# Warm-up matmuls in the start phase and their ordering against the early projection products that share a PSUM bank

A Trainium2 kernel in Tile, reviewed for correctness before it was run.

## The reference

~~~python
import math
import jax, jax.numpy as jnp
from jax import lax
import numpy as np
D_MODEL = 1024
BATCH = 1
SEQ = 512
DEPTH = 1
ATT_PATTERNS = ((128, 1), (512, 4), (2048, 16))
ATT_GROUPS = len(ATT_PATTERNS)
ATT_HEADS = 8
ATT_HEAD_DIM = 64
ATT_WIDTH = ATT_HEADS * ATT_HEAD_DIM
ATT_BLOCK = 128
RWKV_WIDTH = D_MODEL
RWKV_HEAD_DIM = 64
RWKV_HEADS = RWKV_WIDTH // RWKV_HEAD_DIM
DECAY_LORA = 64
AAA_LORA = 64
GATE_LORA = 160
D_FF = 2816
CONV_WIDTH = 3
N_BRANCHES = 2
ATT_IN = ATT_GROUPS * 3 * ATT_WIDTH
RWKV_IN = 3 * RWKV_WIDTH + DECAY_LORA + AAA_LORA + GATE_LORA
GATE_IN = N_BRANCHES * D_MODEL
N_IN = ATT_IN + RWKV_IN + GATE_IN
RMS_EPS = 1e-6
GN_EPS = 64e-5
kernel_name = 'hybrid_dilated_attn_rwkv7_convffn_adaln'
def rms_norm(x, w):
    xf = x.astype(jnp.float32)
    y = xf * lax.rsqrt(jnp.mean(xf * xf, axis=-1, keepdims=True) + RMS_EPS)
    return (y * w).astype(x.dtype)
def dilated_window_attention(q, k, v, window, dilation):
    b, s, h, e = q.shape
    back = window // dilation
    sub_len = -(-s // dilation)
    n_blk = -(-sub_len // ATT_BLOCK)
    s_pad = n_blk * ATT_BLOCK * dilation
    def to_blocks(t):
        t = jnp.pad(t, ((0, 0), (0, s_pad - s), (0, 0), (0, 0)))
        return t.reshape(b, n_blk, ATT_BLOCK, dilation, h, e)
    def with_prev(t):
        prev = jnp.concatenate([jnp.zeros_like(t[:, :1]), t[:, :-1]], axis=1)
        return jnp.concatenate([prev, t], axis=2)
    qb = to_blocks(q)
    kc = with_prev(to_blocks(k))
    vc = with_prev(to_blocks(v))
    scores = jnp.einsum('bnqrhe,bnkrhe->bnrhqk', qb, kc).astype(jnp.float32) * (e ** -0.5)
    qi = jnp.arange(ATT_BLOCK)[:, None]
    kj = jnp.arange(2 * ATT_BLOCK)[None, :]
    dist = qi + ATT_BLOCK - kj
    kpos = jnp.arange(n_blk)[:, None] * ATT_BLOCK + kj - ATT_BLOCK
    valid = ((dist >= 0) & (dist <= back))[None] & (kpos >= 0)[:, None, :]
    scores = jnp.where(valid[None, :, None, None], scores, -jnp.inf)
    m = jnp.max(scores, axis=-1, keepdims=True)
    p = jnp.exp(scores - m)
    den = jnp.sum(p, axis=-1)
    num = jnp.einsum('bnrhqk,bnkrhe->bnqrhe', p, vc.astype(jnp.float32))
    den_q = jnp.transpose(den, (0, 1, 4, 2, 3))
    out = (num / den_q[..., None]).reshape(b, s_pad, h, e)[:, :s]
    lse = (jnp.transpose(m[..., 0], (0, 1, 4, 2, 3)) + jnp.log(den_q)).reshape(b, s_pad, h)[:, :s]
    return out, lse
def attention_mixer(z):
    b, s, _ = z.shape
    qkv = z.reshape(b, s, ATT_GROUPS, 3, ATT_HEADS, ATT_HEAD_DIM)
    outs, lses = [], []
    for g, (window, dilation) in enumerate(ATT_PATTERNS):
        o, l = dilated_window_attention(qkv[:, :, g, 0], qkv[:, :, g, 1], qkv[:, :, g, 2], window, dilation)
        outs.append(o)
        lses.append(l)
    wts = jax.nn.softmax(jnp.stack(lses), axis=0)
    out = jnp.sum(wts[..., None] * jnp.stack(outs), axis=0)
    return out.reshape(b, s, ATT_WIDTH).astype(z.dtype)
def rwkv7_mixer(z, mu, w0, w2, a0, a2, g2, k_k, k_a, r_k, lnx_w, lnx_b):
    f32 = jnp.float32
    b, s, _ = z.shape
    z_prev = jnp.pad(z, ((0, 0), (1, 0), (0, 0)))[:, :s]
    z = z + (z_prev - z) * mu
    c = RWKV_WIDTH
    r, k, v, w_low, a_low, g_low = jnp.split(
        z, [c, 2 * c, 3 * c, 3 * c + DECAY_LORA, 3 * c + DECAY_LORA + AAA_LORA], axis=-1)
    w_log = -jax.nn.softplus(-(w0 + jnp.tanh(w_low) @ w2).astype(f32)) - 0.5
    decay = jnp.exp(-jnp.exp(w_log))
    a = jax.nn.sigmoid((a0 + a_low @ a2).astype(f32))
    g = jax.nn.sigmoid(g_low) @ g2
    k_mod = k.astype(f32) * (1.0 + (a - 1.0) * k_a)
    def heads(t):
        return t.astype(f32).reshape(b, s, RWKV_HEADS, RWKV_HEAD_DIM)
    kk = heads(k * k_k)
    kk = kk / jnp.maximum(jnp.sqrt(jnp.sum(kk * kk, axis=-1, keepdims=True)), 1e-12)
    r_h, k_h, v_h, w_h, a_h = heads(r), heads(k_mod), heads(v), heads(decay), heads(a)
    def step(state, inp):
        r_t, w_t, k_t, v_t, aa_t, bb_t = inp
        sa = jnp.einsum('bhvk,bhk->bhv', state, aa_t)
        state = state * w_t[:, :, None, :] + sa[..., None] * bb_t[:, :, None, :] + v_t[..., None] * k_t[:, :, None, :]
        return state, jnp.einsum('bhvk,bhk->bhv', state, r_t)
    tm = lambda t: jnp.swapaxes(t, 0, 1)
    state0 = jnp.zeros((b, RWKV_HEADS, RWKV_HEAD_DIM, RWKV_HEAD_DIM), f32)
    _, y = lax.scan(step, state0, (tm(r_h), tm(w_h), tm(k_h), tm(v_h), tm(-kk), tm(kk * a_h)))
    y = tm(y)
    mean = jnp.mean(y, axis=-1, keepdims=True)
    var = jnp.mean(jnp.square(y - mean), axis=-1, keepdims=True)
    y = ((y - mean) * lax.rsqrt(var + GN_EPS)).reshape(b, s, c) * lnx_w + lnx_b
    bonus = (jnp.sum(r_h * k_h * r_k, axis=-1, keepdims=True) * v_h).reshape(b, s, c)
    return ((y + bonus) * g).astype(z.dtype)
def conv_ffn(h, w_up, conv_w, conv_b, w_down):
    s = h.shape[1]
    u = h @ w_up
    up = jnp.pad(u, ((0, 0), (CONV_WIDTH - 1, 0), (0, 0)))
    u = conv_b + sum(conv_w[j] * up[:, j:j + s] for j in range(CONV_WIDTH))
    gate, val = jnp.split(u, 2, axis=-1)
    return (jax.nn.silu(gate) * val) @ w_down
def setup_inputs(seed: int = 0) -> dict:
    key = jax.random.key(seed)
    ks = iter(jax.random.split(key, 32))
    f32 = jnp.float32
    L, D, C = DEPTH, D_MODEL, RWKV_WIDTH
    def nrm(shape, scale):
        return jax.random.normal(next(ks), shape, f32) * scale
    ramp = (jnp.arange(C, dtype=f32) / (C - 1)) ** 0.85
    inputs = {}
    inputs['x'] = nrm((BATCH, SEQ, D), 1.0)
    inputs['c'] = nrm((BATCH, D), 1.0)
    inputs['w_ada'] = nrm((L, D, 6 * D), 0.3 * D ** -0.5)
    inputs['b_ada'] = nrm((L, 6 * D), 0.02)
    inputs['norm1_w'] = 1.0 + nrm((L, D), 0.05)
    inputs['w_in'] = nrm((L, D, N_IN), D ** -0.5)
    inputs['b_gate'] = nrm((L, GATE_IN), 0.1)
    inputs['mu_shift'] = jax.random.uniform(next(ks), (L, RWKV_IN), f32)
    inputs['w0'] = -6.5 + 5.0 * ramp + nrm((L, C), 0.1)
    inputs['w2'] = nrm((L, DECAY_LORA, C), 0.1 * DECAY_LORA ** -0.5)
    inputs['a0'] = nrm((L, C), 0.1)
    inputs['a2'] = nrm((L, AAA_LORA, C), AAA_LORA ** -0.5)
    inputs['g2'] = nrm((L, GATE_LORA, C), GATE_LORA ** -0.5)
    inputs['k_k'] = 0.85 + nrm((L, C), 0.05)
    inputs['k_a'] = 1.0 + nrm((L, C), 0.05)
    inputs['r_k'] = nrm((L, RWKV_HEADS, RWKV_HEAD_DIM), 0.1)
    inputs['lnx_w'] = 1.0 + nrm((L, C), 0.05)
    inputs['lnx_b'] = nrm((L, C), 0.02)
    inputs['w_att_out'] = nrm((L, ATT_WIDTH, D), ATT_WIDTH ** -0.5)
    inputs['w_rwkv_out'] = nrm((L, C, D), C ** -0.5)
    inputs['w_o'] = nrm((L, D, D), D ** -0.5)
    inputs['norm2_w'] = 1.0 + nrm((L, D), 0.05)
    inputs['w_up'] = nrm((L, D, 2 * D_FF), D ** -0.5)
    inputs['conv_w'] = nrm((L, CONV_WIDTH, 2 * D_FF), CONV_WIDTH ** -0.5)
    inputs['conv_b'] = nrm((L, 2 * D_FF), 0.02)
    inputs['w_down'] = nrm((L, D_FF, D), D_FF ** -0.5)
    inputs['norm_f_w'] = 1.0 + nrm((D,), 0.05)
    return inputs
def reference(x, c, w_ada, b_ada, norm1_w, w_in, b_gate, mu_shift, w0, w2, a0, a2, g2, k_k, k_a, r_k,
              lnx_w, lnx_b, w_att_out, w_rwkv_out, w_o, norm2_w, w_up, conv_w, conv_b, w_down, norm_f_w):
    for l in range(DEPTH):
        ada = (c @ w_ada[l] + b_ada[l])[:, None, :]
        sh1, sc1, gt1, sh2, sc2, gt2 = jnp.split(ada, 6, axis=-1)
        h = rms_norm(x, norm1_w[l]) * (1.0 + sc1) + sh1
        proj = h @ w_in[l]
        att_in, rwkv_in, gate_in = jnp.split(proj, [ATT_IN, ATT_IN + RWKV_IN], axis=-1)
        y_att = attention_mixer(att_in) @ w_att_out[l]
        y_rwkv = rwkv7_mixer(rwkv_in, mu_shift[l], w0[l], w2[l], a0[l], a2[l], g2[l], k_k[l], k_a[l],
                             r_k[l], lnx_w[l], lnx_b[l]) @ w_rwkv_out[l]
        g_att, g_rwkv = jnp.split(jax.nn.sigmoid(gate_in + b_gate[l]), N_BRANCHES, axis=-1)
        x = x + gt1 * ((g_att * y_att + g_rwkv * y_rwkv) @ w_o[l])
        h = rms_norm(x, norm2_w[l]) * (1.0 + sc2) + sh2
        x = x + gt2 * conv_ffn(h, w_up[l], conv_w[l], conv_b[l], w_down[l])
    return rms_norm(x, norm_f_w)
_drawn_inputs = setup_inputs
def setup_inputs(seed=0):
    import zlib
    import numpy as np
    out = dict(_drawn_inputs(seed))
    spreads = {}
    factors = {'b_ada': 3.007,
     'norm1_w': 5.862,
     'b_gate': 8.0,
     'w2': 64.0,
     'a0': 8.0,
     'k_k': 200.0,
     'k_a': 7.638,
     'lnx_w': 200.0,
     'lnx_b': 200.0,
     'norm2_w': 29.544,
     'conv_b': 64.0,
     'w0': 6.216}
    for name, (base, spread) in spreads.items():
        noise = np.random.default_rng([zlib.crc32(name.encode()), seed]).standard_normal(out[name].shape)
        drawn = base * np.exp(spread * noise) if base else spread * noise
        out[name] = __import__('jax').numpy.asarray(drawn.astype(out[name].dtype))
    for name, factor in factors.items():
        out[name] = (out[name] * factor).astype(out[name].dtype)
    return out
~~~

## The kernel before

This version deadlocked:

~~~text
DeadlockException: Deadlock detected!
Tile early_43_295 (needed by I-296, InstMatmult from kernel.py::118) is waiting for a slot of tag 'early3' of pool 'stps' (bufs=1); all of that tag's slots are held by warm_10_151.
Tile araw_90_551 (needed by I-552, InstDMACopy from kernel.py::416) is waiting for a slot of tag 'araw' of pool 'sx' (bufs=10); all of that tag's slots are held by araw_61_393, araw_63_403, araw_65_418, araw_68_430, araw_72_457, araw_74_464, araw_77_479, araw_80_493, araw_85_538, araw_88_544.
If the tiles on a line above must be live at the same time, raise bufs= for their tag or give some of them another tag.
  line 2100, in kernel: with _tile.TileContext(nc) as tc:
~~~

Parts that the change does not touch are left out, as marked.

~~~python
import heapq
import math
from contextlib import ExitStack
import concourse.bass as bass
import concourse.tile as tile
from concourse import mybir
from concourse._compat import with_exitstack
from concourse.masks import make_identity
F32 = mybir.dt.float32
F32R = mybir.dt.float32r
AF = mybir.ActivationFunctionType
ALU = mybir.AluOpType
AX = mybir.AxisListType
PSUM = bass.MemoryType.PSUM
DRAM = bass.MemoryType.DRAM
P = 128
S = 512
D = 1024
KD = D // P
NT = S // P
FF = 2816
NFF = FF // P
ATT_W = 512
ATT_IN = 4608
RW_IN = 3360
GATE0 = ATT_IN + RW_IN
C = 64
NCH = S // C
BIG = 1e30
RMS_EPS = 1e-6
GN_EPS = 64e-5
HALF_DECAY = 0.5 * math.exp(-0.5)
HN = 100
# ... lines 34 to 38 left out
class Plan:
    HOP = 0.2
# ... lines 41 to 97 left out
C_, E_, W_, V_, I_, M_, S_, U_ = 0.0, 1.0, 2.0, 200.0, 200.15, 220.0, 1.0, 10.0
class Late:
    pool = None
    def tile(self, *a, **kw):
        return self.pool.tile(*a, **kw)
class Layer:
# ... lines 104 to 138 left out
    def load_w(self, src, kt, n, pool=None, size=1024, **kw):
        raw = (pool or self.wp).tile([P, size], F32, name=self.n("raw"), **(dict(tag="raw", bufs=2) | kw))
# ... lines 141 to 143 left out
    def halves_w(self, kt, n, pool=None, tag="w", **kw):
        size = max(1024, kt * n)
        hl = []
        for x in ("hi", "lo"):
            t = (pool or self.wp).tile([P, size], F32R, tag=tag + x, name=self.n(tag + x), **kw)
# ... lines 149 to 158 left out
    def consts(self):
        nc, ctx, tc = self.nc, self.ctx, self.tc
        self.cp = cp = ctx.enter_context(tc.tile_pool(name="cp", bufs=1))
        self.dr = ctx.enter_context(tc.tile_pool(name="dr", bufs=1, space=DRAM))
        self.ident = cp.tile([P, P], F32, name="ident")
        make_identity(nc, self.ident)
        few = cp.tile([P, 8], F32, name="few")
# ... lines 166 to 168 left out
        self.cols = cp.tile([P, 4, P], F32, name="cols")
        self.col = {}
        self.mask = cp.tile([P, 2, P], F32, name="mask")
        self.cen = cp.tile([P, P], F32, name="cen")
        self.bones = cp.tile([P, P], F32R, name="bones")
# ... lines 174 to 195 left out
    def vec_cols(self, b, items, pool, psum, take, deps=(), marks=()):
# ... lines 197 to 207 left out
        def load():
            rows = d["rows"] = pool.tile([P, P], F32, name=f"rows{b}", tag=f"rows{b}")
# ... lines 210 to 223 left out
    def vec_rest(self, pool, psum, take, deps):
# ... lines 225 to 233 left out
        def scaled(name, m, a):
            s = self.col[name]
            o = cp.tile([P, s.shape[1]], F32, name=self.n(name))
# ... lines 237 to 251 left out
    def rstd_of(self, pool, ss, n):
        nc = self.nc
        v = pool.tile([P, 1], F32, tag="vv", name=self.n("vv"))
# ... lines 255 to 258 left out
        r = pool.tile([P, 1], F32, tag="rs", name=self.n("rs"))
        nc.gpsimd.tensor_tensor(r, v, self.mhalf, op=ALU.pow)
        return r
    def ada_rest(self):
# ... lines 263 to 265 left out
        for part, name in ((2, "gt1"), (3, "sh2"), (4, "sc2"), (5, "gt2")):
            d, prev = {}, None
            for k in range(KD):
                def load(k=k, d=d, part=part):
                    d["raw", k] = self.accp.tile([P, D], F32, tag="araw", name=self.n("araw"), bufs=2)
                    nc.sync.dma_start(d["raw", k], self.w_ada[0][k * P : (k + 1) * P, part * D : (part + 1) * D])
                def step(k=k, d=d):
                    raw, ck = d["raw", k], self.col["c"][:, k : k + 1]
                    if k == 0:
                        d["acc"] = self.accp.tile([P, D], F32, tag="acc", name=self.n("acc"), bufs=2)
# ... lines 276 to 283 left out
            if name in ("sh2", "sc2"):
                self.ada2[name] = self.cp.tile([P, KD], F32, name=name)
                def cols(d=d):
                    d["ps"] = self.aps.tile([P, 256], F32, tag="po", name=self.n("ada"), bufs=2)
# ... lines 288 to 294 left out
            else:
                self.ada2[name] = self.dr.tile([1, D], F32, name=name + "_d")
                def row(d=d, part=part):
                    d["row"] = self.accp.tile([1, D], F32, tag="row", name=self.n("row"), bufs=1)
                    nc.sync.dma_start(d["row"], self.b_ada[:, part * D : (part + 1) * D])
                t0 = pl.add("DMA", 0.3, row, [prev], W_ + self.bodies, take=("row",), lag=2.0, name="ada")
                for q in range(4):
                    def rows(q=q, d=d):
                        d["ps", q] = self.aps.tile([P, 256], F32, tag="po", name=self.n("ada"), bufs=2)
# ... lines 304 to 311 left out
        self.g2c = self.cp.tile([P, KD], F32, name="g2c")
# ... lines 313 to 315 left out
    def norm_T(self, xn, n, hi, lo, g, b, pool, psp):
        nc = self.nc
        for kq in range(0, KD, 4):
# ... lines 319 to 321 left out
            for k in range(kq, kq + 4):
                t = pool.tile([P, P], F32, tag="hf", name=self.n("hf"))
# ... lines 324 to 330 left out
    def begin(self):
        self.rw_ctx = ExitStack()
        one = ("wv v0 v12 o1 row qk00 qk10 qk01 qk11 qk02 qk12 t kk2 fb fk ein cs bk rk km sh l2 l2l gp0 gp1 inv xs mp g2 xo xy "
               "sq yts").split()
        two = "raw w mm sp acc ht wvraw attT sc sm pr pts pt po araw2 acc2 px k gg y ld psb".split()
        self.pl = Plan(**{x: 1 for x in one}, **{x: 2 for x in two}, uv=2, araw=10, ekraw=4)
        self.bodies = 0
        rp = self.rp = self.rw_ctx.enter_context(self.tc.tile_pool(name="rp", bufs=1, reuse_waits="tile"))
        self.mbd = [rp.tile([P, P], F32, name=f"mbd{i}") for i in range(4)]
        self.lw = rp.tile([P, S], F32R, name="lw")
        self.la = rp.tile([P, S], F32R, name="la")
        self.sg0h = rp.tile([P, S], F32R, name="sg0h")
        self.sg0l = rp.tile([P, S], F32R, name="sg0l")
        self.sg1 = rp.tile([96, S], F32R, name="sg1")
    def start(self):
        nc, tc, pl, cp = self.nc, self.tc, self.pl, self.cp
        self.hhi = self.hp.tile([P, KD, S], F32R, name="hhi")
        self.hlo = self.hp.tile([P, KD, S], F32R, name="hlo")
        es = self.att_ctx = ExitStack()
        self.ek = es.enter_context(tc.tile_pool(name="ek", bufs=1, reuse_waits="tile"))
        self.ap = es.enter_context(tc.tile_pool(name="ap", bufs=1, reuse_waits="tile"))
        self.wk = es.enter_context(tc.tile_pool(name="awk", bufs=2, reuse_waits="tile"))
        self.aps, self.accp, self.awl = [Late() for _ in range(3)]
        first, self.acc_ctx = ExitStack(), ExitStack()
        sx = first.enter_context(tc.tile_pool(name="sx", bufs=1, side="right", reuse_waits="tile"))
        sp = first.enter_context(tc.tile_pool(name="stps", bufs=1, space=PSUM, reuse_waits="tile"))
        psp = lambda s, tag="sp", bufs=2: sp.tile([P, 512], F32, tag=tag, name=self.n(s), bufs=bufs)
        D_ = lambda us, fn, deps=(), prio=W_, **kw: pl.add("DMA", us, fn, deps, prio, marks=("start",), **kw)
# ... lines 359 to 370 left out
        for i in range(56):
            t = pe(2.05 if i == 0 else 0.45 if i < 8 else 0.23, warm, [t], 50.0, name="warm")
        xt, ready = {}, []
        for i in range(NT):
            s = {}
            def load(i=i):
                xt[i] = sx.tile([P, D], F32, name=f"xt{i}")
                nc.sync.dma_start(xt[i], self.x[0][i * P : (i + 1) * P, :])
            def square(i=i, s=s):
                s["ss"] = sx.tile([P, 1], F32, tag="ss", name=self.n("ss"), bufs=4)
                jk = self.hlo[:, 2 * i : 2 * i + 2, :].rearrange("p k s -> p (k s)")
                nc.scalar.activation(jk, xt[i], AF.Square, accum_out=s["ss"])
            def var(s=s):
                s["v"] = sx.tile([P, 1], F32, tag="vv", name=self.n("vv"), bufs=4)
                nc.vector.tensor_scalar(s["v"], s["ss"], 1.0 / D, RMS_EPS, op0=ALU.mult, op1=ALU.add)
            def root(s=s):
                s["r"] = sx.tile([P, 1], F32, tag="rs", name=self.n("rs"), bufs=4)
# ... lines 388 to 400 left out
        self.g1c, self.sh1 = [cp.tile([P, KD], F32, name=x) for x in ("g1c", "sh1")]
# ... lines 402 to 404 left out
        def v_tiles():
            vd["w"] = [self.ek.tile([P, 2048], F32R, tag="wv" + x, name=self.n("wv"), bufs=1).rearrange(
                "p (k f) -> p k f", k=KD) for x in ("hi", "lo")]
        last, halves, summed = [{} for _ in range(4)], [], None
        STRAIGHT, PARTS = [(6, 7), (), (), ()], [(0, 2), (2, 4), (4, 6), (6, 8)]
        for c, (c0, c1) in enumerate(PARTS):
            a, n = {}, (c1 - c0) * P
            prev, straight = None, []
            for k in range(KD):
                def load(k=k, a=a, c0=c0, n=n):
                    a[k] = sx.tile([P, 512], F32, tag="araw", name=self.n("araw"), bufs=10)[:, : 2 * n]
# ... lines 416 to 418 left out
                def step(k=k, a=a, n=n):
                    ck = self.col["c"][:, k : k + 1]
                    if k == 0:
                        a["acc"] = sx.tile([P, 512], F32, tag="acc", name=self.n("acc"), bufs=2)[:, : 2 * n]
# ... lines 423 to 450 left out
            gs = dve(0.4, biased, [summed], 0.5, give=("sp",), name="ada")
            nh = 2 if c == 0 else 1
            for k in range(c0, c1):
                done = []
                for hf in range(nh):
                    d, mine, m = {}, range(hf * NT // nh, (hf + 1) * NT // nh), S // nh
                    def turn(k=k, d=d, mine=mine):
                        d["ps"] = psp("tr")
# ... lines 459 to 461 left out
                    def scaled(k=k, d=d, m=m):
                        d["t"] = sx.tile([P, S], F32, tag="ht", name=self.n("ht"), bufs=2)[:, :m]
# ... lines 464 to 470 left out
                    def lo(k=k, d=d, m=m, hf=hf):
                        sl = slice(hf * m, (hf + 1) * m)
                        nc.vector.tensor_tensor(self.hlo[:, k, sl], d["t"], self.hhi[:, k, sl], op=ALU.subtract)
                    t = pe(0.5 if nh == 1 else 0.28, turn, [ready[i] for i in mine] + [summed if k == c1 - 1 and k > c0 else before],
                           2.0 + k + 0.1 * hf, take=("sp",), name="turn")
                    if c == 0:
                        th = sca(0.8 if nh == 1 else 0.5, hi_first, [t, gs], 0.9, name="h hi")
                        t = sca(0.8 if nh == 1 else 0.5, scaled, [th], take=("ht",), give=("sp",), name="h")
                    else:
                        t = sca(0.65, scaled, [t, gs], take=("ht",), give=("sp",), name="h")
                        th = t = sca(0.62, hi, [t], name="h hi")
                    done.append((th, dve(0.7 if nh == 1 else 0.4, lo, [t], 1.2, give=("ht",), name="h lo")))
                halves.append(done)
                self.hk.append(done[0][1] if nh == 1 else pl.join([x for _, x in done]))
        for c in range(4):
            w = {}
            def rows(c=c, w=w):
                w["raw"] = self.ek.tile([P, 2, 512], F32, tag="raw", name=self.n("raw"), bufs=4)
# ... lines 489 to 493 left out
            def rows_hi(w=w):
                w["w"] = [self.wp.tile([P, 2, 512], F32R, tag="w" + x, name=self.n("w" + x)) for x in ("hi", "lo")]
# ... lines 496 to 498 left out
            def v_load(c=c, w=w):
                w["v"] = self.ek.tile([P, 2, 256], F32, tag="wvraw", name=self.n("wvraw"), bufs=2)
# ... lines 501 to 510 left out
            t = sca(1.07, rows_hi, [t], 2.0, take=("w",), name="rows hi")
            wt = dve(1.25, rows_lo, [t], 2.0, give=("ekraw",), name="rows lo")
            t = D_(0.75, v_load, prio=W_ + c + 0.5, take=("wvraw",), lag=2.0, name="v rows")
            t = sca(0.6, v_hi, [t], 2.1, take=() if c else ("wv",), name="v hi")
            vt = dve(0.7, v_lo, [t], 2.1, give=("wvraw",), name="v lo")
            for k in (2 * c, 2 * c + 1):
                done = halves[k]
                nh = len(done)
                def prod(k, e, hf, part, w=w, nh=nh):
                    if k == 0 and hf == 0 and part < 2:
                        pms[e] = psp("early", f"early{e}", 1)
                    sl = slice(hf * S // nh, (hf + 1) * S // nh)
                    wh, wl = [x[:, k % 2, e * P : e * P + P] for x in w["w"]]
                    hh, hl = [x[:, sl] for x in self.hT(k)]
# ... lines 525 to 529 left out
                for hf, (th, tl) in enumerate(done):
                    for e in range(4):
                        go = lambda part, k=k, e=e, hf=hf, prod=prod: lambda: prod(k, e, hf, part)
                        old = [t for x, t in last[e].items() if x == hf or nh == 1 or (k == 0 and x == 0)]
                        pr = U_ + 0.1 * k + 0.01 * e + 0.04 * hf
                        if c == 0:
                            t = pe(0.48 / nh, go(1), [wt, th, *old], pr, name="early")
                            t = pe(0.24 / nh, go(2), [t, tl], pr + 0.015, name="early")
                        else:
                            t = pe(0.71, go(0), [wt, tl, *old], pr, name="early")
                        if nh == 1:
                            last[e].clear()
                        last[e][hf] = t
                for b in (0, 2):
                    self.v_unit(vd, b, k, 0.1 * k + (0.05 if k < KD - 1 else -0.05), [vt, done[b // 2 if nh == 2 else 0][1]], ("start",))
            prods = [t for x in last for t in x.values()]
            pl.join(prods, give=("w",), marks=("start",))
        self.early = [self.wk.tile([P, 2, S], F32, tag=f"qk{part}1", name=f"early{part}", bufs=1) for part in range(2)]
        self.early_t = []
        for e in range(4):
            def out(e=e):
                dst = self.early[e // 2][:, e % 2, :]
                if e < 2:
                    nc.scalar.activation(dst, pms[e], AF.Copy, scale=-0.125)
                else:
                    nc.vector.tensor_copy(dst, pms[e])
            self.early_t.append((sca if e < 2 else dve)(0.65, out, [prods[e - 4]], take=(f"qk{e // 2}1",) if e % 2 == 0 else (),
                                                        name="early"))
        self.v_first = vd
        def close():
            first.close()
            self.aps.pool = es.enter_context(tc.tile_pool(name="aps", bufs=2, space=PSUM, reuse_waits="tile"))
            self.awl.pool = es.enter_context(tc.tile_pool(name="awl", bufs=1, reuse_waits="tile"))
            self.accp.pool = self.acc_ctx.enter_context(tc.tile_pool(name="accp", bufs=1, side="right", reuse_waits="tile"))
        self.wide = pl.add("NO", 0, close, [t for t in pl.tasks if "start" in t.marks], name="wide")
    def masks(self):
        nc = self.nc
        self.m0 = m0 = self.ap.tile([P, 256], F32, name="m0")
        self.m12 = m12 = self.ap.tile([P, 256], F32, name="m12")
# ... lines 569 to 576 left out
    def share_rows(self):
        nc = self.nc
        self.heads = self.awl.tile([P, 2, S], F32R, tag="qk12", name="heads", bufs=1)[:, 0, :]
        t = self.awl.tile([P, 2, S], F32R, tag="qk02", name="share", bufs=1)
# ... lines 581 to 588 left out
    def mask2(self):
        nc = self.nc
        res = self.ap.tile([P, 4], F32, name="res")
# ... lines 592 to 612 left out
    def v_out(self, d, b, t, room="v0"):
        def out():
            if b == 0:
                d["v"] = (self.ek.tile([P, 4, 256], F32, tag="raw", name=self.n("v"), bufs=4) if room == "ekraw" else
                          self.accp.tile([P, 4, 256], F32, tag="v0", name=self.n("v"), bufs=1))
# ... lines 618 to 620 left out
    def attention(self):
        nc, tc, pl = self.nc, self.tc, self.pl
        self.att_d = self.dr.tile([P, 4, S], F32, name="att_d")
        st_d = [self.dr.tile([S, 16], F32, name=f"st_d{i}") for i in range(2)]
        ap, wk = self.ap, self.wk
        o = [ap.tile([P, 4, S], F32, name="o0"), None]
        stt = [ap.tile([P, 4, 2, 8], F32, name=f"stat{i}") for i in range(2)]
# ... lines 628 to 634 left out
        def proj_T(g, part, hf):
            tag = f"qk{part}{g}"
            d, ts = {}, []
            for i in range(2):
# ... lines 639 to 641 left out
                def out(i=i, b=b):
                    if i == 0:
                        d["t"] = (self.accp, wk, self.awl)[g].tile([P, 2, S], F32, tag=tag, name=self.n("qk"), bufs=1)
# ... lines 645 to 656 left out
        def proj_V(hf):
# ... lines 658 to 660 left out
            for q in range(2):
                def load(q=q):
                    d["raw", q] = self.ek.tile([P, 4, 256], F32, tag="wvraw", name=self.n("wvraw"), bufs=2)
                    nc.sync.dma_start(d["raw", q], self.w_in[0][q * 512 : q * 512 + 512, 1024 + hf * 256 :][:, :256]
                                      .rearrange("(k p) f -> p k f", p=P))
                def hi(q=q):
                    if q == 0:
                        d["w"] = [self.ek.tile([P, 2048], F32R, tag="wv" + x, name=self.n("wv"), bufs=1).rearrange(
# ... lines 669 to 677 left out
        def proj_V12(hf):
            d, los = {}, []
            o_ = self.bodies = self.bodies + 1
            for c in range(4):
                def load(c=c):
                    raw = d["raw", c] = self.ek.tile([P, 2, 512], F32, tag="wvraw", name=self.n("wvraw"), bufs=2)
# ... lines 684 to 688 left out
                def hi(c=c):
                    if c == 0:
                        lo4 = [self.ek.tile([P, 2048], F32R, tag="wv" + x, name=self.n("wvlo"), bufs=1).rearrange(
                            "p (k f) -> p k f", f=512) for x in ("hi", "lo")]
                        d["lo"] = [lo4[c // 2][:, 2 * (c % 2) : 2 * (c % 2) + 2] for c in range(4)]
                    d["hi", c] = self.ek.tile([P, 2, 512], F32R, tag="raw", name=self.n("wvhi"), bufs=4)
# ... lines 695 to 701 left out
            for b in range(4):
# ... lines 703 to 717 left out
                def out(b=b):
                    if b == 0:
                        d["v"] = self.awl.tile([P, 4, 512], F32, tag="v12", name=self.n("v12"), bufs=1)
# ... lines 721 to 724 left out
        def attend(gi, hf, order, blocks, width, mask, V, ready, prio):
            last, pos, scs, got = {0: [], 1: []}, {}, [], []
            S0, E0 = S_ + prio, E_ + prio
            for n, i, new, end in order:
                d = {"sc": {}, "pr": {}}
                wd = width(n)
                hd = lambda h, i=i: hf * 4 + i * 2 + h
                def scores(n=n, i=i, d=d):
                    for h in range(2):
                        d["sc"][h] = self.aps.tile([P, 256], F32, tag="sc", name=self.n("sc"), bufs=2)
# ... lines 735 to 739 left out
                def stat(h, n=n, d=d, wd=wd, hd=hd):
                    d["sm", h] = wk.tile([P, 256], F32, tag="sm", name=self.n("sm"))
# ... lines 742 to 745 left out
                def exp(h, n=n, d=d, wd=wd, hd=hd):
                    d["pr"][h] = wk.tile([P, 256], F32, tag="pr", name=self.n("pr"))
                    nc.scalar.activation(d["pr"][h][:, :wd], d["sm", h][:, :wd], AF.Exp,
                                         bias=stt[gi][:, n, 0, hd(h) : hd(h) + 1], scale=-1.0,
                                         accum_out=stt[gi][:, n, 1, hd(h) : hd(h) + 1])
                def turn(d=d, wd=wd):
                    d["pt"] = self.aps.tile([P, 2, 256], F32, tag="pt", name=self.n("pt"), bufs=2)
                    for h in range(2):
                        for j in range(0, wd, P):
                            self.tr(d["pt"][:, h, j : j + P], d["pr"][h][:, j : j + P],
                                    h == 0 and j == 0, h == 1 and j == wd - P)
                def turned(i=i, d=d, wd=wd):
                    d["pts"] = wk.tile([P, 2, 256], F32, tag="pts", name=self.n("pts"))
                    (nc.vector.tensor_copy if i else nc.scalar.copy)(d["pts"][:, :, :wd], d["pt"][:, :, :wd])
                def values(n=n, i=i, d=d, new=new, end=end):
                    if new:
                        pos[n] = self.aps.tile([P, 256], F32, tag="po", name=self.n("po"), bufs=2)
# ... lines 763 to 768 left out
                def out(n=n, i=i, new=new):
                    i0 = i if new else 0
                    if gi and o[1] is None:
                        o[1] = ap.tile([P, 4, S], F32, tag="o1", name="o1")
# ... lines 773 to 778 left out
                for h in range(2):
                    t = dve(0.51 if wd == 256 else 0.37, lambda h=h, stat=stat: stat(h), [sc], E0, take=("sm",), give=("sc",),
                            name="stat")
                    prs.append(sca(0.7 if wd == 256 else 0.58, lambda h=h, exp=exp: exp(h), [t], E0, take=("pr",), give=("sm",),
                                   name="exp"))
                stats[gi].extend(prs)
                t = pe(0.46 * wd / 256, turn, prs, S0, take=("pt",), give=("pr", "pr"), name="pt")
                t = (dve if i else sca)(0.68 if wd == 256 else 0.42, turned, [t], E0, take=("pts",), give=("pt",), name="pts")
                got.append((t, values, out, new, end, i, 0.05 + 0.45 * wd / 256))
# ... lines 788 to 821 left out
        def room(x):
            n = self.n("pk")
            if x == 0:
                return [two(self.awl.tile([P, 2, S], F32R, tag=t, name=n + t, bufs=1)) for t in ("qk02", "qk12", "v12")]
            if x == 1:
                t = ap.tile([P, 2, 2, S], F32R, tag="o1", name=n)
                return [two(t[:, y]) for y in range(2)] + [
                    [self.awl.tile([P, S], F32R, tag="attT", name=n + f"a{h}", bufs=2) for h in range(2)]]
            return [two(self.ek.tile([P, 2, S], F32R, tag="raw", name=n + str(y), bufs=4)) for y in range(3)]
# ... lines 831 to 838 left out
        for hf in range(2):
            if hf == 0:
                q, k = [lambda p=p: self.early[p] for p in range(2)]
                qkt = self.early_t
            else:
# ... lines 844 to 872 left out
        self.vec_rest(self.awl, lambda: self.aps.tile([P, 256], F32, tag="po", name=self.n("vec"), bufs=2), "po", [self.wide])
# ... lines 874 to 892 left out
        def pre():
            self.acc_ctx.close()
            pp = self.pp.pool = self.pre_ctx.enter_context(
                tc.tile_pool(name="pp", bufs=1, side="right", reuse_waits="tile"))
            self.sh = pp.tile([P, S + 1], F32, name="sh")
            nc.gpsimd.memset(self.sh[:, 0:1], 0.0)
            self.l2l = pp.tile([P, 2, P], F32R, name="l2l")
            nc.gpsimd.tensor_scalar(self.l2l, self.ident.unsqueeze(1).to_broadcast([P, 2, P]), 0.0, 0.0,
                                    op0=ALU.mult, op1=ALU.add)
            self.one0 = pp.tile([P, NCH, C + 1], F32, name="one0")
# ... lines 903 to 906 left out
        oth = [ap.tile([P, 4, 2, 8], F32, name=f"oth{i}") for i in range(2)]
# ... lines 908 to 914 left out
        for gi in range(2):
            a, b = stt[gi], oth[gi]
            mn, ea, eb, dn = [ap.tile([P, 4, 8], F32, name=f"{s}{gi}") for s in ("mn", "ea", "eb", "dn")]
# ... lines 918 to 934 left out
        for gi in range(2):
            d = {}
            def turn(gi=gi, d=d):
                d["ps"] = self.aps.tile([P, S], F32, tag="pt", name=self.n("pe"), bufs=2)
# ... lines 939 to 947 left out
        for i in range(4):
            d = {}
            def turn(gi, i=i, d=d):
                d["w", gi] = self.aps.tile([P, S], F32, tag="pt", name=self.n("pw"), bufs=2)
# ... lines 952 to 954 left out
            def out(i=i, d=d):
                d["t"] = self.awl.tile([P, S], F32, tag="attT", name=self.n("attT"), bufs=2)
# ... lines 957 to 964 left out
    def rwkv(self, tail):
# ... lines 966 to 969 left out
        def open_():
            self.att_ctx.close()
            pool = lambda st, room, name, bufs=1, **kw: setattr(
                room, "pool", st.enter_context(tc.tile_pool(name=name, bufs=bufs, reuse_waits="tile", **kw)))
# ... lines 974 to 979 left out
        def half():
            nc.vector.tensor_reduce(self.half, self.ident.rearrange("p (q s y) -> p s q y", q=4, s=2), axis=AX.XY,
                                    op=ALU.add)
            self.eye = self.ip.tile([P, 16], F32, name="eye")
# ... lines 984 to 986 left out
        self.y_d = self.dr.tile([P, KD, S], F32, name="y_d")
# ... lines 988 to 1012 left out
        T = mybir.EngineType
        with tc.manual_schedule(engines={T.PE, T.DVE, T.Activation, T.Pool, T.SP}):
            pl.run()
    def psx(self, s):
        return self.pps.tile([P, 512], F32, tag="px", name=self.n(s), bufs=2)
# ... lines 1018 to 1065 left out
    def lora(self):
# ... lines 1067 to 1069 left out
        def gate(c0, n, mu, omu, tb):
            buf = "km" if n == P else "kk2"
            t, d = self.body("lg", col(c0, n), KD,  "mm", lambda: self.mmp("lg")[:n, :], self.hT)
            def out():
                d["t"] = pp.tile([P, S], F32, tag=buf, name=self.n("lt"))[:n, :]
# ... lines 1075 to 1090 left out
        def out():
            d["t"] = pp.tile([P, S], F32, tag="k", name=self.n("lt"), bufs=2)
# ... lines 1093 to 1105 left out
    def early_gate(self, m):
        nc, pl = self.nc, self.pl
        t, d = self.body("gate", self.gate_w(m), KD, "mm", lambda: self.mmp("pg"), self.hT)
        def tanh():
            d["t"] = self.pp.tile([P, S], F32, tag="km", name=self.n("gs"))
            self.gate(m, d["t"], d["pm"])
        def store():
            self.gd[m] = self.dr.tile([P, S], F32, name=f"gate_d{m}")
# ... lines 1114 to 1116 left out
    def pair(self, g, i):
# ... lines 1118 to 1121 left out
        t512 = lambda s, pool=pp, **kw: pool.tile([P, S], F32, tag=s, name=self.n(s), **kw)
# ... lines 1123 to 1127 left out
        V = V_ + 0.1 * m
# ... lines 1129 to 1141 left out
        def l2_load():
            l2 = put("l2", lambda: pp.tile([P, 2, P], F32, tag="l2", name=self.n("l2")))
# ... lines 1144 to 1146 left out
        def l2_hi():
            nc.scalar.copy(put("l2h", lambda: pp.tile([P, 2, P], F32R, tag="l2h", name=self.n("l2h"))), d["l2"])
# ... lines 1149 to 1158 left out
        def cs_tanh():
            cs = put("cs", lambda: pp.tile([P, NCH, C + 1], F32, tag="cs", name=self.n("cs")))
            nc.gpsimd.memset(cs[:, :, 0:1], 0.0)
            act(cs[:, :, 1:], d["pw"].rearrange("p (c j) -> p c j", j=C), AF.Tanh, bias=ch(self.w0h), scale=0.5)
        def pc():
            p = put("pc", lambda: gp.tile([P, NCH], F32, tag="pc", name=self.n("pc"), bufs=2))
# ... lines 1165 to 1198 left out
        def a_row():
            d["ar"] = gp.tile([P, NCH, P], F32, tag="ar", name=self.n("ar"), bufs=2)
            d["bkt"] = [gp.tile([P, 4, P], F32, tag="bkt", name=self.n("bkt")) for q in range(2)]
# ... lines 1202 to 1204 left out
        def k_row():
            d["bk"] = pp.tile([P, NCH, P], F32, tag="bk", name=self.n("bk"))
# ... lines 1207 to 1217 left out
        def norms():
            if i == 0:
                gr["sq"] = gp.tile([P, 16], F32, tag="sq", name=self.n("sq"), bufs=1)
# ... lines 1221 to 1243 left out
        def r_hi():
            d["rk"] = [pp.tile([P, S], F32R, tag=x, name=self.n(x)) for x in ("rh", "rl")]
# ... lines 1246 to 1251 left out
        def gram(q):
            if i == 0 and q == 0:
                gr["gt"] = gp.tile([P, 2, 16, P], F32, tag="gt", name=self.n("gt"), bufs=1)
# ... lines 1255 to 1275 left out
        d["vd"] = shifted(u, lambda b=b: b["pm"], 2, deps=[gr["room"]], out=lambda: put("v", lambda: gp.tile([P, S], F32, tag="v",
# ... lines 1277 to 1282 left out
        def store():
            d["bvd"] = self.dr.tile([P, S], F32, name=f"bv{m}")
# ... lines 1285 to 1290 left out
    def inverse(self, g):
# ... lines 1292 to 1294 left out
        I = I_ + (0.1, 0.2, 0.5, 0.6)[g]
# ... lines 1296 to 1301 left out
        def norms():
            d["sq"] = pp.tile([P, 2, 16], F32, tag="sq2", name=self.n("sq2"))
            nc.gpsimd.tensor_copy(d["sq"], gr["sq"].unsqueeze(1).to_broadcast([P, 2, 16]))
        def recip():
            rn = d["rn"] = pp.tile([P, 32], F32, tag="rn", name=self.n("rn"))
# ... lines 1307 to 1309 left out
        def blocks(j):
            if j == 0:
                d["ld"] = pp.tile([P, 16, 32], F32, tag="lr", name=self.n("ld"))
            e, b, x = quads[j]
            nc.scalar.copy(d["ld"][x : x + 32], blk(e, b, b))
        def turned():
            d["lt"] = pp.tile([P, 32, 32], F32, tag="lt", name=self.n("lt"))
# ... lines 1317 to 1321 left out
        def diagonal():
            f = d["lt"].rearrange("p a b -> p (a b)")
            nc.vector.memset(f[:, ::33], 1.0)
            d["sup"] = pp.tile([P, 14], F32, tag="sup", name=self.n("sup"))
            nc.vector.tensor_copy(d["sup"], f[:, 100::66])
            nc.vector.memset(f[:, 100::66], 0.0)
        def first():
            d["both"] = pp.tile([P, 512 + 784], F32, tag="lr", name=self.n("tt"))
# ... lines 1330 to 1377 left out
        def first_pe():
            pe = d["pe"] = self.cps.tile([P, 512], F32, tag="t", name=self.n("pe"))
# ... lines 1380 to 1396 left out
    def inverse16(self, g):
# ... lines 1398 to 1400 left out
        I = I_ + (0.1, 0.2, 0.5, 0.6)[g]
# ... lines 1402 to 1409 left out
        def norms():
            d["sq"] = pp.tile([P, 2, 16], F32, tag="sq2", name=self.n("sq2"))
            nc.gpsimd.tensor_copy(d["sq"], gr["sq"].unsqueeze(1).to_broadcast([P, 2, 16]))
        def recip():
            rn = d["rn"] = pp.tile([P, 32], F32, tag="rn", name=self.n("rn"))
# ... lines 1415 to 1419 left out
        def blocks(j):
            if j == 0:
                for x in ("lr", "lt"):
                    d[x] = pp.tile([P, D], F32, tag=x, name=self.n(x))
# ... lines 1424 to 1435 left out
        def diagonal():
            f = d["lt"][:, 512:768]
            nc.vector.memset(f[:, ::17], 1.0)
            d["sup"] = pp.tile([P, 6], F32, tag="sup", name=self.n("sup"))
# ... lines 1440 to 1470 left out
        def half_pe(j, q):
            if j + q == 0:
                d["pe"] = self.cps.tile([P, 512], F32, tag="t", name=self.n("pe"))
# ... lines 1474 to 1529 left out
    def chain(self, g):
        nc, pl, cw = self.nc, self.pl, self.cw
        prs, gr = self.prs[g], self.grp[g]
        ps = lambda s, **kw: self.cps.tile([P, 512], F32, tag=s, name=self.n(s), **kw)
# ... lines 1534 to 1536 left out
        T_ = 150.0 if g < 3 else 0.03
# ... lines 1538 to 1549 left out
        def zero(c):
            uvs[c] = cw.tile([P, 2, 256], F32, tag="uv", name=self.n("uv"), bufs=2)
# ... lines 1552 to 1568 left out
        for c in range(NCH):
            e, q, cp = c % 2, c // 4, (c % 4) // 2
            R = [slice(64 * (e ^ i), 64 * (e ^ i) + 64) for i in range(2)]
            X = R[::-1]
# ... lines 1573 to 1586 left out
            def xs(s=s):
                s["xs"] = cw.tile([P, P], F32, tag="xs", name=self.n("xs"), bufs=1)
                nc.scalar.copy(s["xs"], s["xy"][:, :P])
            def mp(c=c, s=s):
                s["mp"] = cw.tile([P, 2, P], F32, tag="mp", name=self.n("mp"), bufs=1)
# ... lines 1592 to 1612 left out
            def out(c=c, s=s):
                if c % 2 == 0:
                    yts[c // 2] = cw.tile([P, 2, P], F32, tag=f"yt{c // 2}", name=self.n("yt"), bufs=1)
# ... lines 1616 to 1643 left out
        for i in range(2):
            m = prs[i]["m"]
            def g2_load(i=i, m=m):
                w = g2[i] = {"raw": cw.tile([P, 2, P], F32, tag="g2", name=self.n("g2"), bufs=1)}
# ... lines 1648 to 1650 left out
            def g2_hi(i=i):
                w = g2[i]
                w["h"] = cw.tile([P, 2, P], F32R, tag="g2h", name=self.n("g2h"), bufs=1)
                nc.scalar.copy(w["h"][:, 0, :], w["raw"][:, 0, :])
                nc.scalar.copy(w["h"][:96, 1, :], w["raw"][:96, 1, :])
            def g2_lo(i=i):
                w = g2[i]
                w["l"] = cw.tile([P, P], F32R, tag="g2l", name=self.n("g2l"), bufs=1)
# ... lines 1659 to 1667 left out
            def gate_out(i=i):
                gg[i] = cw.tile([P, S], F32, tag="gg", name=self.n("gg"), bufs=2)
                nc.scalar.copy(gg[i], gg["p", i])
            def y_load(i=i):
                ys[i] = cw.tile([P, S], F32, tag="y", name=self.n("y"), bufs=2)
# ... lines 1673 to 1710 left out
    def norm(self, yts, t, deps, T_):
# ... lines 1712 to 1714 left out
        def square():
            d["sq"] = cw.tile([P, 4, 64], F32, tag="sq", name=self.n("sq"), bufs=1)
            nc.scalar.activation(d["sq"], y4(), AF.Square, scale=0.125)
        def var():
            vr = cw.tile([P, 8], F32, tag="var", name=self.n("var"))
# ... lines 1720 to 1736 left out
    def gates(self, opened):
        nc = self.nc
        self.p, self.pt = {}, {}
        def load(m):
            self.p[m] = self.pp2.tile([P, S], F32, name=f"gate{m}", tag=f"gate{m}")
            nc.sync.dma_start(self.p[m], self.gd[m])
        def here(m, d):
            self.p[m] = self.pp2.tile([P, S], F32, name=f"gate{m}", tag=f"gate{m}")
# ... lines 1745 to 1751 left out
    def early_gates(self):
        self.tr_ = [self.attp.tile([P, S], F32, name=f"gate{m}", tag=f"gate{m}") for m in range(KD, 2 * KD)]
        for m, t in zip(range(KD, 2 * KD), self.tr_):
            self.nc.sync.dma_start(t, self.gd[m])
    def load_part(self, src, hi, lo, pool, deps, prio):
        nc, pl = self.nc, self.pl
        d = {}
        def load():
            d["t"] = pool().tile([P, S], F32, tag="ld", name=self.n("ld"), bufs=2)
# ... lines 1761 to 1765 left out
    def open_att(self, pool):
        self.attp = pool
        self.ahi, self.alo = [[pool.tile([P, S], F32R, name=f"a{x}{k}", tag=f"gate{KD + 4 * x + k}") for k in range(4)]
                              for x in range(2)]
    def open_late(self, lp):
        self.lp = lp
        self.yhi, self.ylo = [lp.tile([P, KD, S], F32R, name=x, tag=x) for x in ("yhi", "ylo")]
    def att_parts(self, q, opened):
        nc, pl = self.nc, self.pl
        d = {}
        def load():
            d["t"] = self.wp.tile([P, D], F32, tag="raw", name=self.n("raw"), bufs=2).rearrange("p (k s) -> p k s", k=2)
# ... lines 1778 to 1796 left out
    def rwkv_ahead(self, opened):
# ... lines 1798 to 1807 left out
        for m in range(2):
            d = self.body("pr", self.rwkv_w(m), KD, "mm", lambda: self.mmp("pr"),
                          lambda k: (self.yhi[:, k, :], self.ylo[:, k, :]), deps=[opened], late=parts[:6], last=KD - 2)[1]
            self.ahead.append(d)
        third = lambda d, prio: self.weights("pr", d, self.rwkv_w(2), KD, lambda: [
            self.ip.tile([P, D], F32R, tag=x, name=self.n("w")).rearrange("p (k f) -> p k f", k=KD) for x in ("lt", "lr")],
            prio, [self.grp[3]["inv"]])
        self.ahead.append(self.body("pr", self.rwkv_w(2), KD, "psb", lambda: self.psb("pr"),
                                    lambda k: (self.yhi[:, k, :], self.ylo[:, k, :]), late=[opened, *parts[:6]],
                                    last=KD - 2, weights=third)[1])
    def rwkv_prod(self, w, pr, ks):
        yk = lambda k: (self.yhi[:, k, :], self.ylo[:, k, :])
        return self.gemm_ks(pr, lambda k: (w[0][:, k, :], w[1][:, k, :]), yk, ks, KD)
    def rwkv_out(self, mpool, wpool, psp):
        nc = self.nc
        self.mhi = mpool.tile([P, KD, S], F32R, name="mhi", tag="mhi")
        self.mlo = mpool.tile([P, KD, S], F32R, name="mlo", tag="mlo")
        self.wo = []
        late, ahead, prod = KD - 2, self.ahead, self.rwkv_prod
        block = lambda m: dict(w=self.wcol(self.rwkv_w(m), KD), pm=psp("pr"))
        def first(m, k):
            raw = self.load_w(self.rwkv_w(m), KD, P)
            w = [wpool.tile([P, D], F32R, name=self.n("w"), tag=f"wo{x}{k}").rearrange("p (k f) -> p k f", k=KD)
                 for x in ("hi", "lo")]
            self.split(raw, *w)
            return dict(w=w, pm=psp("pr"))
        ahead.extend([first(3, KD - 1), first(4, KD - 2)])
        for m in range(KD):
            w, pr = [ahead[0][x] for x in ("w", "pm")]
            ahead.pop(0)
            prod(w, pr, range(late if m < 3 else 0, KD))
            if 0 < m < KD - 4:
                ahead.append(block(m + 4))
            t = self.tr_[m]
            nc.vector.scalar_tensor_tensor(t, t, 1.0, pr, op0=ALU.add, op1=ALU.mult)
            nc.vector.tensor_tensor(t, t, self.p[m], op=ALU.add)
            nc.scalar.activation(self.mhi[:, m, :], t, AF.Copy, scale=0.5)
# ... lines 1845 to 1861 left out
    def load_wo(self, pool, k):
        hl = []
        for x in ("hi", "lo"):
            hl.append(pool.tile([P, D], F32R, name=f"wo{x}{k}", tag=f"wo{x}{k}"))
# ... lines 1866 to 1868 left out
    def mix_out(self, xp, hp2, tp, psx, psn):
        nc = self.nc
        self.h2hi = hp2.tile([P, KD, S], F32R, name="h2hi", tag="h2hi")
        self.h2lo = hp2.tile([P, KD, S], F32R, name="h2lo", tag="h2lo")
        g1 = xp.tile([P, D], F32, name="gt1b", tag="gb")
        nc.sync.dma_start(g1, self.ada2["gt1"].to_broadcast([P, D]))
        self.x1 = []
        for n in range(NT):
            x1 = xp.tile([P, D], F32, name=f"x1_{n}", tag=f"x1_{n}")
# ... lines 1878 to 1881 left out
            t = tp.tile([P, D], F32, name=self.n("xo"), tag="xn")
            xn = tp.tile([P, D], F32, tag="xn", name=self.n("xn"))
            ss = tp.tile([P, 2], F32, tag="ss2", name=self.n("ss"))
# ... lines 1885 to 1926 left out
    def ffn_up(self, fp, up, psx):
        nc = self.nc
        self.fhi = fp.tile([P, NFF, S], F32R, name="fhi", tag="fhi")
        self.flo = fp.tile([P, NFF, S], F32R, name="flo", tag="flo")
        cw = [self.col[f"cw{j}"] for j in range(3)]
        def conv(z, f, pu):
            ch = lambda a: a[:, z * NFF + f : z * NFF + f + 1]
            u = up.tile([P, S], F32, name=self.n("u"), tag=f"u{z}", bufs=2)
# ... lines 1935 to 1948 left out
    def ffn_down(self, xp, op, psx):
        nc = self.nc
        g2 = xp.tile([P, D], F32, name="gt2b", tag="gb")
        nc.sync.dma_start(g2, self.ada2["gt2"].to_broadcast([P, D]))
        nf = op.tile([P, D], F32, name="nf", tag="nf", bufs=1)
# ... lines 1954 to 1965 left out
        def finish(n, u, ss, cuts):
            rs = op.tile([P, 1], F32, tag="rs", name=self.n("rs"))
# ... lines 1968 to 1976 left out
        for n in range(NT):
            t = op.tile([P, D], F32, name=self.n("xo"), tag="xo")
            u = op.tile([P, D], F32, name=self.n("uo"), tag="uo", bufs=4)
            parts = [(0, 0, 512), (1, 512, 1024)] if n < NT - 1 else [(0, 0, 512), (1, 512, 768), (1, 768, 1024)]
            ss, sofar = op.tile([P, 3], F32, name=self.n("ss"), tag="ss2", bufs=4), None
            acc = op.tile([P, 2], F32, name=self.n("ms"), tag="ms")
            late = n == NT - 1
            weighted = lambda c0, c1: nc.vector.tensor_tensor(u[:, c0:c1], t[:, c0:c1], nf[:, c0:c1], op=ALU.mult)
            for x, (hf, c0, c1) in enumerate(parts):
# ... lines 1986 to 2000 left out
                jk = op.tile([P, 512], F32, name=self.n("jk"), tag="jk")
# ... lines 2002 to 2024 left out
def hybrid_layer_kernel(ctx, tc, out, *args, dbg=None):
    ins = dict(zip(_INS, args))
    L = Layer(ctx, tc, ins, out, dbg)
    pool = lambda name, bufs=1, **kw: tc.tile_pool(name=name, bufs=bufs, reuse_waits="tile", **kw)
    L.consts()
    L.wp = ctx.enter_context(pool("wp", 2))
    def psum(es, name, bufs, **kw):
        p = es.enter_context(pool(name, bufs, space=PSUM, **kw))
        return lambda s: p.tile([P, 512], F32, tag=name, name=L.n(s))
# ... lines 2034 to 2079 left out
_INS = ['x', 'c', 'w_ada', 'b_ada', 'norm1_w', 'w_in', 'b_gate', 'mu_shift', 'w0', 'w2', 'a0', 'a2', 'g2',
        'k_k', 'k_a', 'r_k', 'lnx_w', 'lnx_b', 'w_att_out', 'w_rwkv_out', 'w_o', 'norm2_w', 'w_up',
        'conv_w', 'conv_b', 'w_down', 'norm_f_w']
_OUTS = [((1, 512, 1024), 'float32')]
def kernel(**inputs):
# ... lines 2085 to 2091 left out
    for name in _INS:
        a = _np.ascontiguousarray(inputs[name])
        arrays[f"in_{name}_dram"] = a
        args.append(nc.dram_tensor(f"in_{name}_dram", a.shape, _mybir.dt.from_np(a.dtype), kind="ExternalInput").ap())
    outs = []
    for i, (shape, dtype) in enumerate(_OUTS):
        dt = _mybir.dt.from_np(_np.dtype(dtype))
        outs.append(nc.dram_tensor(f"out_{i}_dram", shape, dt, kind="ExternalOutput").ap())
# ... lines 2100 to 2104 left out
~~~

## The change

The start phase keeps TensorE busy with dummy identity matmuls while the first loads and the adaLN sums are under way, so that the array clock is up when real work arrives. The dummy matmuls borrow the PSUM slot `early3`, which the fourth early q/k product needs later. This version shortens the chain from 56 to 44 matmuls and keeps its last task as `warmed`. The first products of block 3 at k = 0 now depend on `warmed`, so the borrowed bank is free when the real accumulator takes it.

~~~diff
--- before.py
+++ after.py
@@ -367,10 +367,11 @@
             if not wm:
                 wm["ps"] = psp("warm", "early3", 1)
             self.mm(wm["ps"][:, :P], self.ident, self.ident, True, True)
         t = None
-        for i in range(56):
+        for i in range(44):
             t = pe(2.05 if i == 0 else 0.45 if i < 8 else 0.23, warm, [t], 50.0, name="warm")
+        warmed = t
         xt, ready = {}, []
         for i in range(NT):
             s = {}
             def load(i=i):
@@ -532,9 +533,9 @@
                         go = lambda part, k=k, e=e, hf=hf, prod=prod: lambda: prod(k, e, hf, part)
                         old = [t for x, t in last[e].items() if x == hf or nh == 1 or (k == 0 and x == 0)]
                         pr = U_ + 0.1 * k + 0.01 * e + 0.04 * hf
                         if c == 0:
-                            t = pe(0.48 / nh, go(1), [wt, th, *old], pr, name="early")
+                            t = pe(0.48 / nh, go(1), [wt, th, *old, warmed if k == 0 and e == 3 else None], pr, name="early")
                             t = pe(0.24 / nh, go(2), [t, tl], pr + 0.015, name="early")
                         else:
                             t = pe(0.71, go(0), [wt, tl, *old], pr, name="early")
                         if nh == 1:
~~~

## The check

The check is the build for the chip, then a run in the instruction-level simulator with its race detector on. The run must end, and the outputs must be finite and agree with the reference within bounds. The ways it can end:

A. it passes
B. a data race: two accesses to the same memory (SBUF, PSUM or DRAM) that nothing orders, a PSUM bank conflict among them
C. a semaphore race: a wait that different increments can meet, or an increment or clear that is not ordered with a wait and can change what the wait sees
D. deadlock or hang: instructions wait on each other for ever, whether the build finds the cycle, the simulator stops, or the run times out
E. NaN or inf turns up in an output or on the way
F. wrong values: finite, but they differ from the reference by more than the check allows
G. a read of memory that was never written or still holds another tile's data, or an access out of bounds
H. the build refuses the kernel: no space, an operand or instruction that the hardware rules do not allow, or a check of the builder such as low-precision accumulation
I. the chip stops the program with an error

## The review, before the run

**1. The `early3` slot (the old deadlock).** Tag `early3` of pool `stps` has one buffer.
- It has two tenants: the warm tile, `psp("warm", "early3", 1)`, and `pms[3]`, `psp("early", f"early{e}", 1)`.
- The plan holds no take/give count for this tag, so only task dependencies can order the tenants.
- Warm tasks carry 50.0 and early products `U_ + ...`, about 10. Since critical tags such as `C_` and `E_` are the small numbers, the small number wins.
- The old plan could therefore put the e = 3 product into the PE stream ahead of remaining warm matmuls. The slot then waited for instructions queued behind its own waiter.
- The warm tasks are chained by `[t]`, so `warmed` implies all 44.
- `pms[3]` is created only at k = 0, hf = 0, part 1 (`part < 2`). That is the `go(1)` task, which receives `warmed`.
- Part 2, the second half and every later k follow through `t` and `old`. No path to `pms[3]` avoids the new dependency.

**2. The second line of the old report (`araw`).** All ten holders, `araw_61` to `araw_88`, have instruction numbers 393 and up, after blocked I-296.
- The `araw` tag is counted (`araw=10`, `bufs=10`).
- Its consumers stand in ordered streams behind work that needs PE (`turn`, `summed`, `acc` slots). With PE stuck they cannot drain.
- This reads as a consequence of item 1. Lines 423–450 are hidden, so it is not fully closed.

**3. Can the new edge close a cycle in the plan?** Warm tasks depend only on earlier warm tasks and take no counted resource in the visible lines.
- More urgent PE work can delay them, but that work is finite.
- Holding back e = 3 keeps the c = 0 `w` pair until the join. With two `w` buffers, later `rows_hi` tasks wait, PE runs dry, and the warm tasks proceed.
- The chain is budgeted at 2.05 + 7·0.45 + 36·0.23 = 13.48 µs, against 16.24 µs before.

**4. `sp` slots.** At c = 0, k = 0 two half turns can hold both `sp` buffers while `hi_first` waits for `gs`, and `summed` appears to need one too. The hidden lines must settle this. The old plan ran through to scheduling without sticking. These tasks also precede the early products, so a shorter warm tail should barely move them.

**5. `None` in the dependency list.** `warmed if k == 0 and e == 3 else None` passes None for most products. The first warm task already passes `[None]`, so `pl.add` accepts it.

**6. Scope.** `warmed` is bound after the loop in `start()` and read directly in the later loop of the same function. Later rebinding of `t` does not touch it.

**7. PSUM contents.** Warm matmuls write 128 columns of the bank with start and stop set, and nothing reads them.
- By the Trainium skill's PSUM page, a first-flagged matmul clears the written bits of the whole bank in the quadrants it writes. Stale warm bits therefore cannot leak into `pms[3]`, provided its first matmul carries the flag.
- The second half must then start without the flag. `(k == 0 and x == 0)` in `old` orders it after the first half, which suits that scheme. The flags themselves are in hidden lines 525–529 and are unchanged.

**8. Races.** Both tenants are written by PE in program order, and the slot release adds its own ordering. The only reader of `pms[3]` is the final VectorE copy, which depends on `prods[e - 4]`. At c = 3, nh is 1 and `last[e]` is cleared, so `prods` has four entries and the index is right. No semaphores are written by hand.

**9. Pool closing.** `close` waits for all tasks marked `start`, and warm work is upstream of `pms[3]` in any case.

**10. Space, shapes, numerics.** No tile, tag, shape or dtype changes. The visible `stps` tags use 2 + 4 banks, as before. The warm count affects no value.

**Least trusted place:** the rest of the plan beyond the old blockage. That build never got past it, and the altered timing reorders later tasks. Another tag shared without a count would appear only now.

Chances: A 0.79, B 0.03, C 0.01, D 0.09, E 0.01, F 0.04, G 0.01, H 0.02, I 0.00.

Forecast: A.

## The result

The version passed the check.

## Why

**The shared slot.** Tag `early3` of pool `stps` has one buffer and two tenants: the warm tile, `psp("warm", "early3", 1)`, and the fourth early accumulator, `psp("early", f"early{e}", 1)` at e = 3. In code the warm loop comes first and the product later. In the failed build the tile names also run in that order: `warm_10_151` held the slot, and `early_43_295`, needed by I-296, waited for it. The slot could come free only after the last warm matmul.

The plan chooses the order of work inside `tc.manual_schedule`. Before the change, nothing visible tied the e = 3 product to the warm chain: its list was `[wt, th, *old]`. Warm tasks carry 50.0 and the products about 10. The likely reading is that the plan put the product into the PE stream with warm matmuls still to come behind it. Most of the `Plan` class and the failed build's PE order are not printed, so this is inferred from the report.

**Why it now holds.** The list is `[wt, th, *old, warmed if k == 0 and e == 3 else None]`. The warm tasks are chained by `[t]`, so `warmed`, the last of the 44, stands for all of them. The tile is created only when `k == 0 and hf == 0 and part < 2`, which for c = 0 is the `go(1)` task. That task carries the edge. Part 2 follows through `t`. The second half follows through `(k == 0 and x == 0)` in `old`, and k = 1 follows through `x == hf`.

**Why the edge adds no new cycle.** Warm tasks depend on nothing but earlier warm tasks and show no `take`. The passing run confirms that no cycle arose.

**The `araw` line.** The ten holders, `araw_61_393` to `araw_88_544`, come before the waiter `araw_90_551` in number, and all come after I-296. The tag's count and `bufs` are both 10. With the `early3` cause removed, the build no longer stops, which fits `araw` being a consequence of a stalled PE.

**Values.** The warm matmuls write the bank with `True, True`, and no visible line reads the result. The passing comparison gives no sign that anything of them reaches `pms[3]`. The flag code of `prod` is left out above.

**Small slips that would have left the order open (not run).**
- With the edge on `go(2)` only, `go(1)` could still create the tile early.
- With `t` in place of `warmed`, the edge would name another task, since `t` is rebound in the loops between.
- With the edge at another e, tag `early3` would stay unguarded.

**Not settled.** Two things changed together: the edge, and the cut from 56 to 44 (by the plan's own figures, 16.24 µs to 13.48 µs). No run has only one of them. The cut might alone have moved the chain clear of the product, but it orders nothing. The edge is what makes the order hold whatever the timing. Whether 56 with the edge also passes is not run.

## On a chip

The pass does not show whether 44 warm matmuls still bring the array up to full clock and keep it there until the real products arrive. The Trainium skill's TensorE page says that the clock gate follows recent activity in a free-running window of about 3.4 µs, so the effect of the cut varies and needs a profile. This bears on speed; nothing shown points to a difference in values on a chip.

## The review in hindsight

The review forecast A and was right. The deciding step was to list both tenants of the one-buffer tag, see that "only task dependencies can order the tenants", and then follow every way to the creation of `pms[3]` back to the task that received `warmed`. It also checked the opposite risk, that the new edge closes a cycle, by noting that warm tasks depend only on each other.

Its treatment of the second deadlock line was sound as far as it went: all ten `araw` holders are numbered after the blocked I-296. It rightly said that lines left out above kept this from being closed, and put the largest share of its remaining doubt on a deadlock (D 0.09), naming tags shared without a count.

One thing is thin. The review weighs the cut from 56 to 44 as altered timing and notes that it affects no value, but does not ask whether the cut alone could have cleared the old blockage. The forecast does not depend on that, since the edge suffices for `early3` either way, but the explanation would have been sharper with the two changes held apart.

## What to carry to other kernels

When a kernel's own plan orders the work, check that a slot shared by two tenants has either a count in the plan or a dependency, direct or through other tasks, from the last use of the first tenant to the task that first writes the second. Look for that edge on the creating task itself, and check that the saved handle is not a variable rebound in between. Where a deadlock report has several lines, compare the instruction numbers: holders that all come after an earlier blocked instruction may be a consequence of it. A changed amount of filler work moves timing but orders nothing.
